# A change to a kernel

A Trainium2 kernel in Tile for eight cores. Each change is traced through the code before it is run; then its result is given, and at the end why.

## The inputs

From the reference program:

~~~python
D_MODEL = 1024
BATCH = 1
SEQ = 1024
DEPTH = 2
N_A_LAYERS = DEPTH // 2
N_B_LAYERS = DEPTH - N_A_LAYERS
CHUNK = 128
GMLP_WIDTH = 2 * D_MODEL
GMLP_GROUPS = 8
N_HEADS = 16
HEAD_DIM = D_MODEL // N_HEADS
D_FF = 4 * D_MODEL
Q_BLOCK = 128
MOD_INIT = 0.5
EPS = 1e-6
kernel_name = "yoco_gmlp_stickbreaking_hybrid"
_drawn_inputs = setup_float32
def setup_float32(seed: int = 0) -> dict:
    key = jax.random.key(0)
    ks = jax.random.split(key, 20)
    D = D_MODEL
    W = GMLP_WIDTH
    def nrm(k, shape, s):
        return jax.random.normal(k, shape, jnp.float32) * s
    return {
        "x": nrm(ks[0], (BATCH, SEQ, D), 1.0),
        "c": nrm(ks[1], (BATCH, D), 1.0),
        "mod_w": nrm(ks[2], (DEPTH, D, 6 * D), MOD_INIT * D ** -0.5),
        "mod_b": nrm(ks[3], (DEPTH, 6 * D), 0.02),
        "norm_g": 1.0 + nrm(ks[4], (DEPTH, 2, D), 0.02),
        "mlp_w_up": nrm(ks[5], (DEPTH, D, D_FF), D ** -0.5),
        "mlp_w_down": nrm(ks[6], (DEPTH, D_FF, D), D_FF ** -0.5),
        "a_w_in": nrm(ks[7], (N_A_LAYERS, D, 2 * W), D ** -0.5),
        "a_v_norm_g": 1.0 + nrm(ks[8], (N_A_LAYERS, W), 0.02),
        "a_w_spatial": nrm(ks[9], (N_A_LAYERS, GMLP_GROUPS, CHUNK, CHUNK), CHUNK ** -0.5),
        "a_b_spatial": 1.0 + nrm(ks[10], (N_A_LAYERS, GMLP_GROUPS, CHUNK), 0.02),
        "a_w_out": nrm(ks[11], (N_A_LAYERS, W, D), W ** -0.5),
        "kv_mod_w": nrm(ks[12], (D, 2 * D), MOD_INIT * D ** -0.5),
        "kv_mod_b": nrm(ks[13], (2 * D,), 0.02),
        "kv_norm_g": 1.0 + nrm(ks[14], (D,), 0.02),
        "kv_w": nrm(ks[15], (D, 2 * D), D ** -0.5),
        "k_norm_g": 1.0 + nrm(ks[16], (HEAD_DIM,), 0.02),
        "b_w_q": nrm(ks[17], (N_B_LAYERS, D, D), D ** -0.5),
        "q_norm_g": 1.0 + nrm(ks[18], (N_B_LAYERS, HEAD_DIM), 0.02),
        "b_w_out": nrm(ks[19], (N_B_LAYERS, D, D), D ** -0.5),
    }
def setup_float32(seed=0):
    import zlib
    import numpy as np
    out = dict(_drawn_inputs(seed))
    spreads = {}
    factors = {'norm_g': 2.775,
     'a_v_norm_g': 8.0,
     'a_b_spatial': 7.583,
     'kv_mod_b': 6.496,
     'kv_norm_g': 8.0,
     'k_norm_g': 8.0,
     'q_norm_g': 8.0}
    for name, (base, spread) in spreads.items():
        noise = np.random.default_rng([zlib.crc32(name.encode()), seed]).standard_normal(out[name].shape)
        drawn = base * np.exp(spread * noise) if base else spread * noise
        out[name] = __import__('jax').numpy.asarray(drawn.astype(out[name].dtype))
    for name, factor in factors.items():
        out[name] = (out[name] * factor).astype(out[name].dtype)
    return out
def setup_inputs():
    return {k: jnp.asarray(v).astype(jnp.bfloat16) for k, v in setup_float32(0).items()}
~~~

## The kernel

This version passes the check below. Parts that the changes do not touch are left out, as marked.

~~~python
from contextlib import ExitStack
import concourse.bass as bass
from concourse import mybir
from concourse.masks import make_identity
ACT = mybir.ActivationFunctionType
ALU = mybir.AluOpType
ENG = mybir.EngineType
BF = mybir.dt.bfloat16
F16 = mybir.dt.float16
F32 = mybir.dt.float32
G = [list(range(8))]
EPS = 1e-6
NEG = -1e30
ALL8 = ("core_a", "core_b", "hbm")
def input_shard_spec():
    return {
        "mlp_w_up": (None, None, ALL8),
        "mlp_w_down": (None, ALL8, None),
        "a_w_spatial": (None, ALL8, None, None),
        "a_b_spatial": (None, ALL8, None),
        "a_v_norm_g": (None, ALL8),
        "a_w_out": (None, ALL8, None),
        "b_w_q": (None, None, ALL8),
        "b_w_out": (None, ALL8, None),
    }
def kernel(tc, ins, outs):
    nc = tc.nc
    out = outs[0]
    pid = nc.sync.partition_id()
    with ExitStack() as es:
        const = es.enter_context(tc.sbuf_pool(name="const", bufs=1))
        wp = es.enter_context(tc.sbuf_pool(name="wp", bufs=1))
        act = es.enter_context(tc.sbuf_pool(name="act", bufs=2))
        mwp_stack = ExitStack()
        mwp = mwp_stack.enter_context(tc.sbuf_pool(name="mwp", bufs=1))
        pp = es.enter_context(tc.psum_pool(name="pp", bufs=4))
        pa = es.enter_context(tc.psum_pool(name="pa", bufs=2))
        def dep(inst, on, sync):
            kind = mybir.DependencyClass.Sync if sync else mybir.DependencyClass.NoSync
            tc.add_manual_dep(inst.ins, on.ins.name,
                              mybir.DependencyInfo(kind, mybir.DependencyReason.DATA), reason="order")
        def rows128(ap):
            return ap.rearrange("(k p) -> k p", p=128)
        def kp(ap):
            return ap.rearrange("(k p) c -> p k c", p=128)
        mw, modb = {}, {}
        def load_mod(i, src, bsrc, n, off, gate=None, pool=mwp, tag=None):
            mw[i] = pool.tile([128, 8, 128 * n], BF, name=f"mw{i}", tag=tag or f"mw{i}")
            modb[i] = const.tile([8, 128], BF, name=f"modb{i}")
            d = nc.sync.dma_start(out=mw[i][:], in_=kp(src)[:, :, bass.ds(pid * (128 * n) + off, 128 * n)])
# ... lines 51 to 87 stand in the diff
        w_out = wp.tile([128, 2, 1024], BF, name="w_out")
        def load_up(l, gate):
            if l == 1:
                up[l] = wp.tile([128, 8, 512], BF, name=f"up{l}")
            dep(nc.sync.dma_start(out=up[l][:], in_=kp(ins["mlp_w_up"][l, :, :])), gate, True)
        def load_dn(l, gate):
            if l == 1:
# ... lines 95 to 108 stand in the diff
        make_identity(nc, ident[:])
        ident16 = const.tile([128, 128], F16, name="ident16")
        onesD = const.tile([128, 128], BF, name="onesD")
        nc.vector.memset(onesD[:], 1.0 / 1024)
        bones = const.tile([128, 128], BF, name="bones")
        nc.vector.memset(bones[:], 0.0)
        for e in range(2):
            nc.vector.memset(bones[64 * e:64 * e + 64, 64 * e:64 * e + 64], 1.0 / 64)
        def mask(name, dt, op, fill, base, cm):
            t = const.tile([128, 128], dt, name=name)
            nc.gpsimd.memset(t[:], 0.0 if fill else 1.0)
            nc.gpsimd.affine_select(out=t[:], in_=t[:], compare_op=op, fill=fill, base=base,
# ... lines 121 to 125 left out
        keep = mask("keep", F16, ALU.is_gt, 0.0, 0, -1)
        nc.gpsimd.tensor_copy(ident16[:], ident[:])
        epsb = const.tile([128, 1], F32, name="epsb")
        nc.vector.memset(epsb[:], EPS)
        def ps_mm(dtype=F32, shape=(128, 512)):
            return pp.tile(list(shape), dtype, name="mm")
        def exchange(dst, src, stream, **word):
            reducing = "reduce" in word
            with tc.collective(replica_groups=G, shared_outs=[dst], shared_ins=[src] if reducing else [],
                               sems=1, stream=stream) as cc:
                inc = cc.remote_dma_broadcast_einops(dst, src, remote_sem=cc.sems[0], **word)
                cc.wait_inc(cc.sems[0], inc, acquire=[dst], acquire_for_writing=[src] if reducing else [])
            return cc.last_trigger
        def allgather(dst, src, stream):
            return exchange(dst, src, stream, repeat="R p f -> S p R f")
        def rscatter(dst, src, stream):
            return exchange(dst, src, stream, reduce="R p (S a) f -> S p (a f)", op=ALU.add, sizes={"S": 8})
        def alltoall(dst, src, stream):
            return exchange(dst, src, stream, rearrange="R p S f -> S p R f")
        def rsqrt(dst, src, scale, w):
            x = act.tile([128, 64], F32, name="rx")[:, 0:w]
            nc.vector.tensor_scalar(x, src, scale, EPS, ALU.mult, ALU.add)
            i = act.tile([128, 64], mybir.dt.int32, name="ri")[:, 0:w]
            nc.vector.tensor_scalar(i, x.bitcast(mybir.dt.int32), 1, None, ALU.arith_shift_right)
            nc.vector.tensor_scalar(i, i, -1.0, 1597463007.0, ALU.mult, ALU.add)
            y = i.bitcast(F32)
            t = act.tile([128, 64], F32, name="rt")[:, 0:w]
            for it in range(3):
                nc.vector.tensor_tensor(t, y, y, ALU.mult)
# ... lines 155 to 173 stand in the diff
            return a[:]
        xT = []
        pending = {0: [], 1: []}
        def absorb(h):
            for kind, t, k0, nk in pending[h]:
                x = xT[h][:, k0:k0 + nk, :].rearrange("p k f -> p (k f)")
                if kind == "fold":
                    nc.vector.tensor_tensor(x, x, t, ALU.add)
                else:
                    ps = ps_mm()
                    for r in range(8):
# ... lines 185 to 205 stand in the diff
                nc.vector.tensor_tensor(own[:], xa[:], s.unsqueeze(2).to_broadcast([128, 8, 64]), ALU.add)
            every = act.tile([128, 8, 512], BF, name="nall")
            trig = allgather(every[:], own[:].rearrange("p k f -> p (k f)"), "AB"[h])
            return every, trig
        cnt = [0]
        def evict_scaled(dst, ps, g, dve_every=2):
            cnt[0] += 1
            if cnt[0] % dve_every:
                nc.scalar.activation(dst, ps, ACT.Copy, scale=g)
            else:
                nc.vector.tensor_scalar(dst, ps, g, None, ALU.mult)
        def rf(t):
            return t.rearrange("p (r f) -> p r f", r=8)
        def project(h, lhs, rhss, gate, pieces=1, a2a=False, hooks={}):
# ... lines 220 to 222 left out
            if a2a:
                recvs = act.tile([128, pieces, 8, 64 * nk], BF, name="recv", tag="hT", bufs=1)
            for k in range(8):
                if k % nk == 0:
                    part = parts[:, k // nk, :, :]
                ps = ps_mm()
# ... lines 229 to 231 left out
                evict_scaled(part[:, :, 64 * kk:64 * kk + 64], rf(ps[:]), gate[:, k:k + 1])
# ... lines 233 to 236 left out
                    else:
                        red = act.tile([128, 64 * nk], BF, name=f"red{nk}")
                        red = red[:]
                        trig = rscatter(red, part, "AB"[h])
                    pending[h].append(("a2a" if a2a else "fold", red, k - kk, nk))
                if k in hooks:
                    hooks[k]()
            return trig
        def mlp(h, l, every, gate, hooks={}, **kw):
            hid = act.tile([128, 4, 512], BF, name="hid")
            for i in range(4):
                ps = ps_mm()
# ... lines 249 to 275 stand in the diff
            vss = mwp.tile([128, 4], F32, name="vss", bufs=2)
            for n2 in range(2):
                ps = ps_mm()
                for n in (2 * n2, 2 * n2 + 1):
                    o = ps[:, 256 * (n % 2):256 * (n % 2) + 256]
                    for k in range(8):
                        nc.tensor.matmul(o, hT[:, k, 128 * n:128 * n + 128], w_in[:, k, 256:512],
                                         start=(k == 0), stop=(k == 7))
                nc.scalar.activation(vg[:, 2 * n2:2 * n2 + 2, :].rearrange("p a b -> p (a b)"), ps[:], ACT.Gelu)
                for n in (2 * n2, 2 * n2 + 1):
                    sq = mwp.tile([128, 256], BF, name="vsq", bufs=2)
                    if n % 2:
                        nc.scalar.activation(sq[:], vg[:, n, :], ACT.Square, accum_out=vss[:, n:n + 1])
                    else:
                        nc.vector.scalar_tensor_tensor(sq[:], vg[:, n, :], 1.0, vg[:, n, :], ALU.mult, ALU.mult,
                                                       accum_out=vss[:, n:n + 1])
            vse = mwp.tile([128, 8, 4], F32, name="vse", bufs=2)
            trig = allgather(vse[:], vss[:], "s")
            gs[h] = dict(vg=vg, vse=vse, hT=hT, u=mwp.tile([128, 2, 512], BF, name="u", bufs=2),
                         uz=mwp.tile([128, 2, 512], BF, name="uz", bufs=2))
            return trig
        def gmlp_u(h, i):
            g = gs[h]
            ps = ps_mm()
            for k in range(8):
# ... lines 301 to 315 stand in the diff
                                     wsn[:, n, :], start=True, stop=True)
                z = mwp.tile([128, 4, 128], F32, name="zg", bufs=2)
                nc.vector.scalar_tensor_tensor(z[:], ps[:].rearrange("p (n t) -> p n t", n=4),
                                               vecs2[:, 8 + i:9 + i],
                                               bsp[:].unsqueeze(1).to_broadcast([128, 4, 128]),
                                               ALU.mult, ALU.add)
                nc.vector.tensor_tensor(g["uz"][:, i, :], z[:].rearrange("p n t -> p (n t)"), g["u"][:, i, :], ALU.mult)
        def gmlp_out(h, **kw):
            uz = gs[h]["uz"]
            return project(h, lambda i, k: w_out[:, i, 128 * k:128 * k + 128], [uz[:, i, :] for i in range(2)],
                           g1_0, **kw)
        qT = const.tile([128, 1024], BF, name="qT")
        kT = const.tile([128, 1024], BF, name="kT")
        vT = const.tile([128, 1032], F32, name="vT")
# ... lines 330 to 372 stand in the diff
            sps = [mwp.tile([128, 8, 512], BF, name=f"sp{e}", tag=("mw1", "sp1")[e]) for e in range(2)]
            for e, j in order:
                c0 = max(0, (j - 4 * h) * 128)
                diag = j >= 4 * h
                z = pa.tile([128, 512], F32, name="az", bufs=3)
                nc.tensor.matmul(z[:, c0:512], kT[64 * e:64 * e + 64, 128 * j:128 * j + 128],
                                 qT[64 * e:64 * e + 64, 512 * h + c0:512 * h + 512],
                                 start=True, stop=not diag)
                if diag:
# ... lines 382 to 389 stand in the diff
            def av(e, j):
                c0, wt = wts.pop((e, j))
                nc.tensor.matmul(po[64 * e:64 * e + 64, c0:512], dv[:, j, 64 * e:64 * e + 64], wt[:, c0:512],
                                 start=(j == nj - 1), stop=(j == 0), skip_group_check=True)
            for n, (e, j) in enumerate(order):
                c0 = max(0, (j - 4 * h) * 128)
                diag = j >= 4 * h
                if j < nj - 1:
                    cp = max(0, (j + 1 - 4 * h) * 128)
                    nc.tensor.matmul(acc[e][:, cp:512], tric[:], sp[e, j + 1][:, cp:512], start=False, stop=False,
                                     skip_group_check=True)
                nc.tensor.matmul(acc[e][:, c0:512], tri[:], sp[e, j][:, c0:512], start=(j == nj - 1), stop=(j == 0),
                                 skip_group_check=True)
                if n >= 2:
                    av(*order[n - 2])
                wt = act.tile([128, 512], F16, name="wt", bufs=4)
                nc.scalar.activation(wt[:, c0:512], acc[e][:, c0:512], ACT.Exp, scale=-1.0)
                if diag:
                    nc.vector.tensor_tensor(wt[:, c0:c0 + 128], wt[:, c0:c0 + 128], keep[:], ALU.mult)
                wts[e, j] = (c0, wt)
            av(*order[-2])
            av(*order[-1])
            oT = act.tile([128, 512], BF, name="oT")
            nc.vector.tensor_tensor(oT[:], po[:], vT[:, 512 * h + 7:512 * h + 519], ALU.add)
            return project(h, lambda i, k: wo[:, k, :], [oT[:]], g1_1)
        def final(h):
            for q in range(2):
                mine = [p for p in pending[h] if p[3] == 4 and p[2] == 4 * q]
                if mine:
                    rest = [p for p in pending[h] if p not in mine]
                    pending[h] = mine
                    absorb(h)
                    pending[h] = rest
                else:
                    absorb(h)
                xb = act.tile([128, 4, 64], BF, name="xb")
                nc.vector.tensor_copy(xb[:], xT[h][:, 4 * q:4 * q + 4, :])
                rows = act.tile([64, 512], BF, name="rows")
                ps = ps_mm(BF, (64, 512))
                for k in range(4):
                    nc.tensor.transpose(ps[:, 128 * k:128 * k + 128], xb[:, k, :], ident[:])
                nc.vector.tensor_copy(rows[:], ps[:])
                fin = act.tile([64, 8, 512], BF, name="fin", tag="nall")
                allgather(fin[:], rows[:], "AB"[h])
# ... lines 434 to 490 stand in the diff
            nc.vector.tensor_copy(wsT[:], wps[:])
            nc.gpsimd.affine_select(out=wsT[:], in_=wsT[:], compare_op=ALU.is_ge, fill=0.0, base=0,
# ... lines 493 to 545 stand in the diff
~~~

## The check

Each version is built for the chip and then run in the instruction-level simulator with its race detector on. The run must end, and the outputs must be finite and agree with the reference within bounds. A version can fail by a data race, a semaphore race, a deadlock, NaN or inf, wrong values, a read of memory that it has not written, or a refusal by the build. The simulator fills memory that was never written with NaN and refuses most reads of bytes that still belong to an earlier tile. Tile gives a tile its slot at its first write; tiles of one tag take their slots in the order in which the code first writes them, while other ready work may be reordered; a deadlock over slots is found when the kernel is built. The race detector takes semaphore waits and drains, with what follows from them, as order. Queue order serves between TensorE's matmuls and transposes, except in the row-tile case below; on another engine it does not order a compute instruction's write after an earlier compute instruction's read, whatever the distance. It also counts as data races, when nothing orders them, two engines on one PSUM bank and 32-partition quadrant, reads included; two matmuls from different row tiles of one tiling mode into one bank and quadrant; and two Pool instructions in which different Q7 cores both read or both write the same 16 partitions, the cores being counted from each operand's start partition. A wait on an engine's compute instruction covers its earlier compute instructions. Most reads of SBUF or PSUM bytes last written under another tensor's name are refused, padding included.

## Change 1, to the kernel above

~~~diff
--- before.py
+++ after.py
@@ -51,37 +51,24 @@
             if gate is not None:
                 dep(d, gate, True)
             nc.sync.dma_start(out=modb[i][0:n, :], in_=rows128(bsrc[bass.ds(pid * (128 * n) + off, 128 * n)]))
-        vec = const.tile([64, 128], BF, name="vec")
-        nc.vector.memset(vec[:], 0.0)
+        cvec = const.tile([8, 128], BF, name="cvec")
+        vec = const.tile([32, 128], BF, name="vec")
+        vec2 = const.tile([32, 128], BF, name="vec2")
         xrow = act.tile([128, 4, 1024], BF, name="xrow", tag="hk", bufs=1)
-        nc.scalar.dma_start(out=vec[0:8, :], in_=rows128(ins["c"][0, :]))
-        load_mod(0, ins["mod_w"][0, :, :], ins["mod_b"][0, :], 2, 0)
-        for n in range(2):
-            nc.scalar.dma_start(out=xrow[:, 2 * n:2 * n + 2, :],
-                                in_=ins["x"][0, 256 * n:256 * n + 256, :].rearrange("(n p) d -> p n d", p=128))
-        nc.scalar.dma_start(out=vec[8:40, :], in_=rows128(ins["norm_g"][:, :, :].flatten()))
         xr = const.tile([128, 1024], BF, name="xr")
-        for h in (1, 0):
-            nc.sync.dma_start(out=xr[64 * h:64 * h + 64, :],
-                              in_=ins["x"][0, bass.ds(pid * 64 + 512 * h, 64), :])
         w_in = wp.tile([128, 8, 512], BF, name="w_in")
         w_in_d = kp(ins["a_w_in"][0, :, :])
-        for s in (1, 0):
-            nc.sync.dma_start(out=w_in[:, :, 256 * s:256 * s + 256],
-                              in_=w_in_d[:, :, bass.ds(pid * 256 + 2048 * s, 256)])
         ws = const.tile([128, 128], BF, name="ws")
-        nc.sync.dma_start(out=ws[:], in_=ins["a_w_spatial"][0, 0, :, :])
         bsp = const.tile([128, 128], BF, name="bsp")
-        nc.sync.dma_start(out=bsp[:], in_=ins["a_b_spatial"][0, 0, :].partition_broadcast(128))
-        vec2 = const.tile([64, 128], BF, name="vec2")
+        def load_x(eng, n):
+            eng.dma_start(out=xrow[:, 2 * n:2 * n + 2, :],
+                          in_=ins["x"][0, 256 * n:256 * n + 256, :].rearrange("(n p) d -> p n d", p=128))
+        nc.scalar.dma_start(out=cvec[:], in_=rows128(ins["c"][0, :]))
+        load_x(nc.scalar, 0)
+        nc.scalar.dma_start(out=vec[:], in_=rows128(ins["norm_g"][:, :, :].flatten()))
         nc.vector.memset(vec2[:], 0.0)
-        nc.sync.dma_start(out=vec2[0:8, :], in_=rows128(ins["kv_norm_g"][:]))
-        nc.sync.dma_start(out=vec2[8:10, :], in_=rows128(ins["a_v_norm_g"][0, :]))
-        for e in range(2):
-            nc.sync.dma_start(out=vec2[10:11, 64 * e:64 * e + 64], in_=ins["k_norm_g"][:].unsqueeze(0))
-            nc.sync.dma_start(out=vec2[11:12, 64 * e:64 * e + 64], in_=ins["q_norm_g"][:, :])
         up, dn = {}, {}
-        wq = wkv = wo = None
+        wqkv = wo = None
         for l in range(1):
             up[l] = wp.tile([128, 8, 512], BF, name=f"up{l}")
             dn[l] = wp.tile([128, 4, 1024], BF, name=f"dn{l}")
@@ -95,14 +82,13 @@
                 dn[l] = wp.tile([128, 4, 1024], BF, name=f"dn{l}")
             dep(nc.sync.dma_start(out=dn[l][:], in_=kp(ins["mlp_w_down"][l, :, :])), gate, True)
         def load_qkv(gate):
-            nonlocal wq, wkv, wo
+            nonlocal wqkv, wo
             w = wp.tile([128, 8, 512], BF, name="wqkvo", tag="w_in")
-            wq, wkv = w[:, :, 384:512], w[:, :, 0:256]
-            wo = w[:, :, 256:384]
-            dep(nc.sync.dma_start(out=wq, in_=kp(ins["b_w_q"][0, :, :])), gate, True)
+            wqkv, wo = w[:, :, 0:384], w[:, :, 384:512]
+            dep(nc.sync.dma_start(out=w[:, :, 256:384], in_=kp(ins["b_w_q"][0, :, :])), gate, True)
             kvd = kp(ins["kv_w"][:, :])
             for s in range(2):
-                nc.sync.dma_start(out=wkv[:, :, 128 * s:128 * s + 128],
+                nc.sync.dma_start(out=w[:, :, 128 * s:128 * s + 128],
                                   in_=kvd[:, :, bass.ds(pid * 128 + 1024 * s, 128)])
             nc.sync.dma_start(out=wo, in_=ins["b_w_out"][0, :, :].rearrange("p (k c) -> p k c", k=8))
         ident = const.tile([128, 128], BF, name="ident")
@@ -155,19 +141,36 @@
                 nc.vector.scalar_tensor_tensor(t, t, -0.5, x, ALU.mult, ALU.mult)
                 y2 = dst if it == 2 else y
                 nc.vector.scalar_tensor_tensor(y2, t, 1.5, y, ALU.add, ALU.mult)
-        def gemv(i, n):
+        def gemv(*groups):
+            tot = sum(n for _, n in groups)
+            i0 = groups[0][0]
             ps = ps_mm(F32, (128, 8))
-            for b in range(n):
-                for k in range(8):
-                    nc.tensor.matmul(ps[:, b:b + 1], mw[i][:, k, 128 * b:128 * b + 128], cT[:, k:k + 1],
-                                     start=(k == 0), stop=False)
-                nc.tensor.matmul(ps[:, b:b + 1], modb[i][0:n, :], ident[0:n, b:b + 1], start=False, stop=True)
-            mine = const.tile([128, n], F32, name=f"mm_{i}")
-            nc.vector.tensor_copy(mine[:], ps[:, 0:n])
-            every = const.tile([128, 8, n], F32, name=f"me_{i}")
+            o = 0
+            for i, n in groups:
+                for b in range(n):
+                    for k in range(8):
+                        nc.tensor.matmul(ps[:, o + b:o + b + 1], mw[i][:, k, 128 * b:128 * b + 128], cT[:, k:k + 1],
+                                         start=(k == 0), stop=False)
+                    nc.tensor.matmul(ps[:, o + b:o + b + 1], modb[i][0:n, :], ident[0:n, b:b + 1],
+                                     start=False, stop=True)
+                o += n
+            mine = const.tile([128, tot], F32, name=f"mm_{i0}")
+            nc.vector.tensor_copy(mine[:], ps[:, 0:tot])
+            every = const.tile([128, 8, tot], F32, name=f"me_{i0}")
             allgather(every[:], mine[:], "s")
-            flat = every[:].rearrange("p r b -> p (r b)")
-            return [flat[:, 8 * v:8 * v + 8] for v in range(n)]
+            def vectors():
+                res, o = [], 0
+                for i, n in groups:
+                    if len(groups) == 1:
+                        flat = every[:].rearrange("p r b -> p (r b)")
+                    else:
+                        t = const.tile([128, 8, n], F32, name=f"mv_{i}")
+                        nc.vector.tensor_copy(t[:], every[:, :, o:o + n])
+                        flat = t[:].rearrange("p r b -> p (r b)")
+                    res += [flat[:, 8 * v:8 * v + 8] for v in range(n)]
+                    o += n
+                return res
+            return vectors
         def scaled(dst_name, sc, g):
             a = const.tile([128, 8], F32, name=dst_name)
             nc.vector.scalar_tensor_tensor(a[:], sc, 1.0, g, ALU.add, ALU.mult)
@@ -185,21 +188,29 @@
                         nc.tensor.matmul(ps[:, 0:64 * nk], ident[:], t[:, r, :], start=(r == 0), stop=(r == 7))
                     nc.vector.tensor_tensor(x, x, ps[:, 0:64 * nk], ALU.add)
             pending[h] = []
-        def norm(h, a=None, s=None):
+        def rsqrt_act(dst, src, scale):
+            nc.scalar.activation(dst, src, ACT.Ln, scale=scale, bias=epsb[:])
+            nc.scalar.activation(dst, dst, ACT.Exp, scale=-0.5)
+        nst = {}
+        def norm_a(h, a=None):
             absorb(h)
             sq = act.tile([128, 8, 64], BF, name="nsq", bufs=1)
             nc.scalar.activation(sq[:], xT[h][:], ACT.Square)
+            xa = None
             if a is not None:
                 xa = act.tile([128, 8, 64], F32, name="nxa", bufs=1)
                 nc.vector.tensor_tensor(xa[:], xT[h][:], a.unsqueeze(2).to_broadcast([128, 8, 64]), ALU.mult)
+            nst[h] = sq, xa
+        def norm_b(h, s=None):
+            sq, xa = nst[h]
             ps = ps_mm(F32, (128, 64))
             for k in range(8):
                 nc.tensor.matmul(ps[:], onesD[:], sq[:, k, :], start=(k == 0), stop=(k == 7))
             rstd = act.tile([128, 64], F32, name="nrstd")
-            rsqrt(rstd[:], ps[:], 1.0, 64)
+            rsqrt_act(rstd[:], ps[:], 1.0)
             rb = rstd[:].unsqueeze(1).to_broadcast([128, 8, 64])
             own = act.tile([128, 8, 64], BF, name="nown")
-            if a is None:
+            if s is None:
                 nc.vector.tensor_tensor(own[:], xT[h][:], rb, ALU.mult)
             else:
                 nc.vector.tensor_tensor(xa[:], xa[:], rb, ALU.mult)
@@ -249,27 +260,13 @@
                 for k in range(8):
                     nc.tensor.matmul(rf(ps[:]), up[l][:, k, 128 * i:128 * i + 128],
                                      every[:, :, 64 * k:64 * k + 64], start=(k == 0), stop=(k == 7))
-                if i % 2:
-                    r = act.tile([128, 512], F32, name="relu")
-                    nc.scalar.activation(r[:], ps[:], ACT.Relu)
-                    nc.scalar.activation(hid[:, i, :], r[:], ACT.Square)
-                else:
-                    r = act.tile([128, 512], F32, name="relu")
-                    nc.scalar.activation(r[:], ps[:], ACT.Relu)
-                    nc.vector.tensor_tensor(hid[:, i, :], r[:], r[:], ALU.mult)
+                r = act.tile([128, 512], F32, name="relu")
+                nc.scalar.activation(r[:], ps[:], ACT.Relu)
+                nc.vector.tensor_tensor(hid[:, i, :], r[:], r[:], ALU.mult)
                 if ("up", i) in hooks:
                     hooks["up", i]()
             return project(h, lambda i, k: dn[l][:, i, 128 * k:128 * k + 128], [hid[:, i, :] for i in range(4)],
                            gate, hooks=hooks, **kw)
-        def modulate(every, a, s, name, on_act=False):
-            hT = act.tile([128, 8, 512], BF, name=name, bufs=1)
-            for k in range(8):
-                src = every[:, :, 64 * k:64 * k + 64]
-                if on_act:
-                    nc.scalar.activation(rf(hT[:, k, :]), src, ACT.Identity, bias=s[:, k:k + 1], scale=a[:, k:k + 1])
-                else:
-                    nc.vector.tensor_scalar(rf(hT[:, k, :]), src, a[:, k:k + 1], s[:, k:k + 1], ALU.mult, ALU.add)
-            return hT
         gs = {}
         def gmlp_v(h, hT):
             vg = mwp.tile([128, 4, 256], BF, name="vg", bufs=2)
@@ -301,15 +298,18 @@
                 nc.tensor.matmul(ps[:], w_in[:, k, 128 * i:128 * i + 128], g["hT"][:, k, :],
                                  start=(k == 0), stop=(k == 7))
             nc.scalar.activation(g["u"][:, i, :], ps[:], ACT.Gelu)
-        def gmlp_z(h):
+        def gmlp_s(h):
             g = gs[h]
             vr = mwp.tile([128, 4], F32, name="vr", bufs=2)
             nc.vector.tensor_reduce(vr[:], g["vse"][:].rearrange("p r n -> p n r"), mybir.AxisListType.X, ALU.add)
             rsqrt(vr[:], vr[:], 1.0 / 2048, 4)
-            wsn = mwp.tile([128, 4, 128], BF, name="wsn", bufs=2)
+            g["wsn"] = wsn = mwp.tile([128, 4, 128], BF, name="wsn", bufs=2)
             for n in range(4):
                 nc.vector.tensor_scalar(wsn[:, n, :], wsT[:], vr[:, n:n + 1], None, ALU.mult)
-            for i in range(2):
+        def gmlp_z(h, i):
+            g = gs[h]
+            wsn = g["wsn"]
+            if True:
                 ps = ps_mm()
                 for n in range(4):
                     nc.tensor.matmul(ps[:, 128 * n:128 * n + 128], g["vg"][:, n, 128 * i:128 * i + 128],
@@ -330,43 +330,64 @@
         dv = const.tile([128, 8, 128], F16, name="dv")
         rk = const.tile([128, 8, 2], F32, name="rk")
         nc.gpsimd.memset(vT[:, 0:8], 0.0)
+        sh1_1 = sc1_1 = g1_1 = sh2_1 = sc2_1 = g2_1 = kv_sh = kv_sc = a1_1 = a2_1 = akv = None
+        bqkv = const.tile([128, 3], F32, name="bqkv")
+        def fold_modulation():
+            hl = const.tile([128, 2, 8, 2], BF, name="hl")
+            for i, s in enumerate((kv_sh, sh1_1)):
+                nc.vector.tensor_copy(hl[:, i, :, 0], s)
+                nc.vector.tensor_tensor(hl[:, i, :, 1], s, hl[:, i, :, 0], ALU.subtract)
+            ps = ps_mm(F32, (128, 3, 2))
+            for i in range(3):
+                for k in range(8):
+                    nc.tensor.matmul(ps[:, i, :], wqkv[:, k, 128 * i:128 * i + 128], hl[:, i // 2, k, :],
+                                     start=(k == 0), stop=(k == 7))
+            nc.vector.tensor_reduce(bqkv[:], ps[:], mybir.AxisListType.X, ALU.add)
+            for k in range(8):
+                nc.vector.tensor_scalar(wqkv[:, k, 0:256], wqkv[:, k, 0:256], akv[:, k:k + 1], None, ALU.mult)
+                nc.vector.tensor_scalar(wqkv[:, k, 256:384], wqkv[:, k, 256:384], a1_1[:, k:k + 1], None, ALU.mult)
         def qkv(h, e):
-            hk = modulate(e, akv, kv_sh, "hk")
-            hq = modulate(e, a1_1, sh1_1, "hT", on_act=True)
-            ps = ps_mm()
-            for k in range(8):
-                nc.tensor.matmul(ps[:], wkv[:, k, 0:128], hk[:, k, :], start=(k == 0), stop=(k == 7))
+            def proj(i):
+                ps = ps_mm()
+                for k in range(8):
+                    nc.tensor.matmul(rf(ps[:]), wqkv[:, k, 128 * i:128 * i + 128], e[:, :, 64 * k:64 * k + 64],
+                                     start=(k == 0), stop=(k == 7))
+                return ps
+            ps = proj(0)
             sqk = act.tile([128, 512], BF, name="qsq")
-            nc.scalar.activation(sqk[:], ps[:], ACT.Square)
-            nc.vector.tensor_copy(kT[:, 512 * h:512 * h + 512], ps[:])
-            pq = ps_mm()
-            for k in range(8):
-                nc.tensor.matmul(pq[:], wq[:, k, :], hq[:, k, :], start=(k == 0), stop=(k == 7))
+            nc.scalar.activation(sqk[:], ps[:], ACT.Square, bias=bqkv[:, 0:1])
+            nc.vector.tensor_scalar(kT[:, 512 * h:512 * h + 512], ps[:], bqkv[:, 0:1], gqk[:], ALU.add, ALU.mult)
+            pq = proj(2)
             sq = act.tile([128, 512], BF, name="qsq")
-            nc.scalar.activation(sq[:], pq[:], ACT.Square)
+            nc.scalar.activation(sq[:], pq[:], ACT.Square, bias=bqkv[:, 2:3])
             ks = ps_mm(F32, (128, 8))
             for n in range(4):
                 nc.tensor.matmul(ks[:, 2 * n:2 * n + 2], sqk[:, 128 * n:128 * n + 128], bones[:, 0:128:64],
                                  start=True, stop=True)
-            rsqrt(rk[:, 4 * h:4 * h + 4, :].rearrange("p a b -> p (a b)"), ks[:], 1.0, 8)
+            rsqrt_act(rk[:, 4 * h:4 * h + 4, :].rearrange("p a b -> p (a b)"), ks[:], 1.0)
+            pv = ps_mm()
+            for k in range(4):
+                nc.tensor.matmul(rf(pv[:]), wqkv[:, k, 128:256], e[:, :, 64 * k:64 * k + 64],
+                                 start=(k == 0), stop=False)
             ss = ps_mm()
             nc.tensor.matmul(ss[:], bones[:], sq[:], start=True, stop=True)
             rs = act.tile([128, 512], F32, name="qrs", bufs=1)
-            nc.scalar.activation(rs[:], ss[:], ACT.Ln, bias=epsb[:])
-            nc.scalar.activation(rs[:], rs[:], ACT.Exp, scale=-0.5)
-            nc.vector.scalar_tensor_tensor(qT[:, 512 * h:512 * h + 512], pq[:], gqk[:], rs[:], ALU.mult, ALU.mult)
-            ps = ps_mm()
-            for k in range(8):
-                nc.tensor.matmul(ps[:], wkv[:, k, 128:256], hk[:, k, :], start=(k == 0), stop=(k == 7))
+            rsqrt_act(rs[:], ss[:], 1.0)
+            for k in range(4, 8):
+                nc.tensor.matmul(rf(pv[:]), wqkv[:, k, 128:256], e[:, :, 64 * k:64 * k + 64],
+                                 start=False, stop=(k == 7))
+            nc.vector.scalar_tensor_tensor(qT[:, 512 * h:512 * h + 512], pq[:], bqkv[:, 2:3], rs[:], ALU.add, ALU.mult)
             o = 8 + 512 * h
-            nc.vector.tensor_copy(vT[:, o:o + 512], ps[:])
+            nc.vector.tensor_scalar(vT[:, o:o + 512], pv[:], bqkv[:, 1:2], None, ALU.add)
             d = act.tile([128, 512], F16, name="dvT", bufs=1)
             nc.vector.tensor_tensor(d[:], vT[:, o - 1:o + 511], vT[:, o:o + 512], ALU.subtract)
-            pt = ps_mm(F16, (128, 4, 128))
-            for n in range(4):
-                nc.tensor.transpose(pt[:, n, :], d[:, 128 * n:128 * n + 128], ident16[:])
-            nc.vector.tensor_copy(dv[:, 4 * h:4 * h + 4, :], pt[:])
-        def attention(h, mid=None):
+            def transpose_dv():
+                pt = ps_mm(F16, (128, 4, 128))
+                for n in range(4):
+                    nc.tensor.transpose(pt[:, n, :], d[:, 128 * n:128 * n + 128], ident16[:])
+                nc.vector.tensor_copy(dv[:, 4 * h:4 * h + 4, :], pt[:])
+            return transpose_dv
+        def attention(h, early, mid):
             nj = 4 * h + 4
             order = [(e, j) for j in range(nj - 1, -1, -1) for e in range(2)]
             sp = {}
@@ -382,8 +403,8 @@
                     nc.tensor.matmul(z[:, c0:c0 + 128], ident[:], negm[:], start=False, stop=True)
                 sp[e, j] = sps[e][:, j, :]
                 nc.scalar.activation(sp[e, j][:, c0:512], z[:, c0:512], ACT.Softplus, scale=rk[:, j, e:e + 1])
-            if mid:
-                mid()
+            early()
+            mid()
             po = pa.tile([128, 512], F32, name="ao", bufs=1)
             acc = [pa.tile([128, 512], F32, name="az", bufs=3) for e in range(2)]
             wts = {}
@@ -434,57 +455,70 @@
                 nc.sync.dma_start(
                     out=out[0, 512 * h:512 * h + 512, 512 * q:512 * q + 512].rearrange("(r f) d -> f r d", f=64),
                     in_=fin[:])
-        with tc.manual_schedule(engines={ENG.PE, ENG.Activation, ENG.DVE}):
-            vps = ps_mm(BF, (128, 64))
-            nc.tensor.transpose(vps[:], vec[:], ident[0:64, 0:64])
+        with tc.manual_schedule(engines={ENG.PE, ENG.Activation, ENG.DVE, ENG.SP}):
+            nc.scalar.preload_act_table_set("natural_log_exp_and_others")
+            load_mod(0, ins["mod_w"][0, :, :], ins["mod_b"][0, :], 2, 0)
+            load_x(nc.sync, 1)
+            nc.sync.dma_start(out=w_in[:, :, 256:512], in_=w_in_d[:, :, bass.ds(pid * 256 + 2048, 256)])
+            for h in (1, 0):
+                nc.sync.dma_start(out=xr[64 * h:64 * h + 64, :],
+                                  in_=ins["x"][0, bass.ds(pid * 64 + 512 * h, 64), :])
+            nc.sync.dma_start(out=w_in[:, :, 0:256], in_=w_in_d[:, :, bass.ds(pid * 256, 256)])
+            nc.sync.dma_start(out=ws[:], in_=ins["a_w_spatial"][0, 0, :, :])
+            nc.sync.dma_start(out=bsp[:], in_=ins["a_b_spatial"][0, 0, :].partition_broadcast(128))
+            nc.sync.dma_start(out=vec2[8:10, :], in_=rows128(ins["a_v_norm_g"][0, :]))
+            cps = ps_mm(BF, (128, 64))
+            nc.tensor.transpose(cps[:, 0:8], cvec[:], ident[0:8, 0:8])
             cT = const.tile([128, 8], BF, name="cT")
-            nc.vector.tensor_copy(cT[:], vps[:, 0:8])
-            vecs = const.tile([128, 64], F32, name="vecs")
+            nc.vector.tensor_copy(cT[:], cps[:, 0:8])
+            mod0 = gemv((0, 2))
+            vps = ps_mm(BF, (128, 32))
+            nc.tensor.transpose(vps[:], vec[:], ident[0:32, 0:32])
+            vecs = const.tile([128, 32], F32, name="vecs")
             nc.vector.tensor_copy(vecs[:], vps[:])
-            sh1_0, sc1_0 = gemv(0, 2)
             def ng(l, i):
-                o = 8 + (2 * l + i) * 8
+                o = (2 * l + i) * 8
                 return vecs[:, o:o + 8]
             xss = const.tile([128, 4], F32, name="xss")
-            for n in range(4):
-                sq = mwp.tile([128, 1024], BF, name="xsq", tag="zg", bufs=2)
-                if n % 2 == 0:
-                    nc.scalar.activation(sq[:], xrow[:, n, :], ACT.Square, accum_out=xss[:, n:n + 1])
+            xrs = const.tile([128, 4], F32, name="xrs")
+            xps = [ps_mm(BF, (128, 2, 512)) for _ in range(4)]
+            for m in range(2):
+                for n in (2 * m, 2 * m + 1):
+                    sq = mwp.tile([128, 1024], BF, name="xsq", tag="zg", bufs=2)
+                    if n % 2 == 0:
+                        nc.scalar.activation(sq[:], xrow[:, n, :], ACT.Square, accum_out=xss[:, n:n + 1])
+                    else:
+                        nc.vector.scalar_tensor_tensor(sq[:], xrow[:, n, :], 1.0, xrow[:, n, :], ALU.mult, ALU.mult,
+                                                       accum_out=xss[:, n:n + 1])
+                rsqrt_act(xrs[:, 2 * m:2 * m + 2], xss[:, 2 * m:2 * m + 2], 1.0 / 1024)
+                for n in (2 * m, 2 * m + 1):
+                    nc.vector.tensor_scalar(xrow[:, n, :], xrow[:, n, :], xrs[:, n:n + 1], None, ALU.mult)
+                    for k in range(8):
+                        nc.tensor.transpose(xps[k // 2][:, k % 2, 128 * n:128 * n + 128],
+                                            xrow[:, n, 128 * k:128 * k + 128], ident[:])
+            sh1_0, sc1_0 = mod0()
+            a1_0 = scaled("a1_0", sc1_0, ng(0, 0))
+            hT0 = act.tile([128, 8, 512], BF, name="hT", bufs=1)
+            for k in range(8):
+                src = xps[k // 2][:, k % 2, :]
+                if k % 5 not in (1, 3):
+                    nc.vector.tensor_scalar(hT0[:, k, :], src, a1_0[:, k:k + 1], sh1_0[:, k:k + 1], ALU.mult, ALU.add)
                 else:
-                    nc.vector.scalar_tensor_tensor(sq[:], xrow[:, n, :], 1.0, xrow[:, n, :], ALU.mult, ALU.mult,
-                                                   accum_out=xss[:, n:n + 1])
-            xps = ps_mm(BF, (128, 8, 128))
-            for k in range(8):
-                nc.tensor.transpose(xps[:, k, :], xr[:, 128 * k:128 * k + 128], ident[:])
-            xrs = const.tile([128, 4], F32, name="xrs")
-            rsqrt(xrs[:], xss[:], 1.0 / 1024, 4)
-            for n in range(4):
-                nc.vector.tensor_scalar(xrow[:, n, :], xrow[:, n, :], xrs[:, n:n + 1], None, ALU.mult)
+                    nc.scalar.activation(hT0[:, k, :], src, ACT.Identity, bias=sh1_0[:, k:k + 1],
+                                         scale=a1_0[:, k:k + 1])
             for h in range(2):
                 t = const.tile([128, 8, 64], F32, name=f"xT{h}")
                 xT.append(t)
-            nc.scalar.copy(xT[1][:], xps[:, :, 64:128])
-            x1, x1_trig = norm(1)
-            nc.scalar.copy(xT[0][:], xps[:, :, 0:64])
-            dep(nc.sync.dma_start(out=w_out[:], in_=kp(ins["a_w_out"][0, :, :])), x1_trig, True)
-            load_mod(1, ins["mod_w"][0, :, :], ins["mod_b"][0, :], 4, 2048)
-            a1_0 = scaled("a1_0", sc1_0, ng(0, 0))
-            hT0 = act.tile([128, 8, 512], BF, name="hT", bufs=1)
-            for k in range(8):
-                ps = ps_mm(BF)
-                for n in range(4):
-                    nc.tensor.transpose(ps[:, 128 * n:128 * n + 128], xrow[:, n, 128 * k:128 * k + 128], ident[:])
-                if k % 2:
-                    nc.vector.tensor_scalar(hT0[:, k, :], ps[:], a1_0[:, k:k + 1], sh1_0[:, k:k + 1], ALU.mult, ALU.add)
-                else:
-                    nc.scalar.activation(hT0[:, k, :], ps[:], ACT.Identity, bias=sh1_0[:, k:k + 1],
-                                         scale=a1_0[:, k:k + 1])
-            vps = ps_mm(BF, (128, 64))
-            nc.tensor.transpose(vps[:], vec2[:], ident[0:64, 0:64])
-            vecs2 = const.tile([128, 64], F32, name="vecs2")
-            nc.vector.tensor_copy(vecs2[:], vps[:])
-            gqk = const.tile([128, 1], F32, name="gqk")
-            nc.vector.scalar_tensor_tensor(gqk[:], vecs2[:, 10:11], 0.125, vecs2[:, 11:12], ALU.mult, ALU.mult)
+            rps = ps_mm(BF, (128, 8, 128))
+            for k in range(8):
+                nc.tensor.transpose(rps[:, k, :], xr[:, 128 * k:128 * k + 128], ident[:])
+            nc.scalar.copy(xT[1][:], rps[:, :, 64:128])
+            norm_a(1, a1_0)
+            x1, x1_trig = norm_b(1, sh1_0)
+            nc.vector.tensor_copy(xT[0][:], rps[:, :, 0:64])
+            load_mod(1, ins["mod_w"][0, :, :], ins["mod_b"][0, :], 4, 2048, gate=x1_trig)
+            nc.sync.dma_start(out=w_out[:], in_=kp(ins["a_w_out"][0, :, :]))
+            vps2 = ps_mm(BF, (128, 32))
             wps = ps_mm(BF, (128, 128))
             nc.tensor.transpose(wps[:], ws[:], ident[:])
             wsT = const.tile([128, 128], BF, name="wsT")
@@ -493,53 +527,70 @@
                                     pattern=[[1, 128]], channel_multiplier=-1)
             vt0 = gmlp_v(0, hT0)
             load_up(0, vt0)
+            nc.sync.dma_start(out=vec2[0:8, :], in_=rows128(ins["kv_norm_g"][:]))
+            for e in range(2):
+                nc.sync.dma_start(out=vec2[10:11, 64 * e:64 * e + 64], in_=ins["k_norm_g"][:].unsqueeze(0))
+                nc.sync.dma_start(out=vec2[11:12, 64 * e:64 * e + 64], in_=ins["q_norm_g"][:, :])
             gmlp_u(0, 0)
             gmlp_u(0, 1)
-            hT1 = modulate(x1, a1_0, sh1_0, "hk")
+            gmlp_s(0)
+            mod1 = gemv((1, 4))
+            hT1 = act.tile([128, 8, 512], BF, name="hk", bufs=1)
+            for k in range(8):
+                nc.vector.tensor_copy(rf(hT1[:, k, :]), x1[:, :, 64 * k:64 * k + 64])
             vt1 = gmlp_v(1, hT1)
             load_mod(2, ins["mod_w"][1, :, :], ins["mod_b"][1, :], 3, 0, gate=vt1, pool=wp, tag="up1")
             load_mod(4, ins["mod_w"][1, :, :], ins["mod_b"][1, :], 3, 3072, pool=wp, tag="dn1")
-            gmlp_z(0)
-            g1_0, sh2_0, sc2_0, g2_0 = gemv(1, 4)
+            nc.tensor.transpose(vps2[:], vec2[:], ident[0:32, 0:32])
+            vecs2 = const.tile([128, 32], F32, name="vecs2")
+            nc.vector.tensor_copy(vecs2[:], vps2[:])
+            gqk = const.tile([128, 1], F32, name="gqk")
+            nc.vector.scalar_tensor_tensor(gqk[:], vecs2[:, 10:11], 0.125, vecs2[:, 11:12], ALU.mult, ALU.mult)
+            gmlp_z(0, 0)
+            gmlp_z(0, 1)
+            g1_0, sh2_0, sc2_0, g2_0 = mod1()
             a2_0 = scaled("a2_0", sc2_0, ng(0, 1))
             gmlp_u(1, 0)
-            p0 = gmlp_out(0)
+            p0 = gmlp_out(0, hooks={4: lambda: gmlp_s(1)})
             load_dn(0, p0)
+            gmlp_z(1, 0)
             gmlp_u(1, 1)
-            gmlp_z(1)
-            p1 = gmlp_out(1)
-            m0, t = norm(0, a2_0, sh2_0)
-            load_mod(3, ins["kv_mod_w"][:, :], ins["kv_mod_b"][:], 2, 0, gate=t, tag="mw0")
+            gmlp_z(1, 1)
             hold = {}
+            def m0():
+                hold["m0"], t = norm_b(0, sh2_0)
+                load_mod(3, ins["kv_mod_w"][:, :], ins["kv_mod_b"][:], 2, 0, gate=t, tag="mw0")
+            gmlp_out(1, hooks={3: lambda: norm_a(0, a2_0), 5: m0})
             def n1():
-                hold["m1"], t = norm(1, a2_0, sh2_0)
+                hold["m1"], t = norm_b(1, sh2_0)
                 load_qkv(t)
-            p0 = mlp(0, 0, m0, g2_0, hooks={("up", 3): n1})
+            p0 = mlp(0, 0, hold["m0"], g2_0, hooks={("up", 1): lambda: norm_a(1, a2_0), ("up", 2): n1})
+            mod2 = gemv((2, 3), (4, 3), (3, 2))
             load_up(1, p0)
+            def q0():
+                hold["q0"], t = norm_b(0)
             def vectors1():
-                hold["mod"] = gemv(2, 3) + gemv(4, 3)
-                hold["kv"] = gemv(3, 2)
-            def q0():
-                hold["q0"], t = norm(0)
-            p1 = mlp(1, 0, hold["m1"], g2_0, hooks={("up", 3): q0, ("up", 2): vectors1})
+                nonlocal sh1_1, sc1_1, g1_1, sh2_1, sc2_1, g2_1, kv_sh, kv_sc, a1_1, a2_1, akv
+                sh1_1, sc1_1, g1_1, sh2_1, sc2_1, g2_1, kv_sh, kv_sc = mod2()
+                a1_1 = scaled("a1_1", sc1_1, ng(1, 0))
+                a2_1 = scaled("a2_1", sc2_1, ng(1, 1))
+                akv = scaled("akv", kv_sc, vecs2[:, 0:8])
+                fold_modulation()
+            p1 = mlp(1, 0, hold["m1"], g2_0, hooks={("up", 2): lambda: norm_a(0), ("up", 3): q0, 2: vectors1})
             load_dn(1, p1)
-            sh1_1, sc1_1, g1_1, sh2_1, sc2_1, g2_1 = hold["mod"]
-            kv_sh, kv_sc = hold["kv"]
-            a1_1 = scaled("a1_1", sc1_1, ng(1, 0))
-            a2_1 = scaled("a2_1", sc2_1, ng(1, 1))
-            akv = scaled("akv", kv_sc, vecs2[:, 0:8])
-            nc.scalar.preload_act_table_set("natural_log_exp_and_others")
-            qkv(0, hold["q0"])
+            tv = qkv(0, hold["q0"])
             def q1():
-                hold["q1"], t = norm(1)
-            attention(0, q1)
-            qkv(1, hold["q1"])
+                norm_a(1)
+                hold["q1"], t = norm_b(1)
+            attention(0, tv, q1)
+            tv = qkv(1, hold["q1"])
             def m0n():
-                hold["m0"], t = norm(0, a2_1, sh2_1)
-            attention(1, m0n)
+                norm_a(0, a2_1)
+                hold["m0"], t = norm_b(0, sh2_1)
+            attention(1, tv, m0n)
             def m1n():
-                hold["m1"], t = norm(1, a2_1, sh2_1)
-            mlp(0, 1, hold["m0"], g2_1, hooks={("up", 3): m1n})
+                hold["m1"], t = norm_b(1, sh2_1)
+            mlp(0, 1, hold["m0"], g2_1, hooks={("up", 2): lambda: norm_a(1, a2_1), ("up", 3): m1n})
             mlp(1, 1, hold["m1"], g2_1, hooks={("up", 3): lambda: final(0)}, pieces=2, a2a=True)
             final(1)
         mwp_stack.close()
~~~

### Trace

1. The hunks in order.
 - Constants: `vec` becomes `[32,128]`, `cvec` `[8,128]` and `vec2` `[32,128]` are declared; most SP loads move into the scheduled block.
 - `load_qkv`: one view `wqkv` (columns 0:384) and `wo` (384:512) of tag `w_in`.
 - `gemv`: several groups in one PSUM tile and one gather; `vectors()` reads later.
 - `norm` splits into `norm_a`/`norm_b`, with `rsqrt_act` (Ln, Exp) on ScalarE.
 - `mlp`: every relu is squared on VectorE. `modulate` is removed.
 - `gmlp_z` splits into `gmlp_s` and `gmlp_z(h, i)`.
 - `fold_modulation`, a new `qkv`, a delayed `transpose_dv`, and `early` in attention.
 - Main block: SP joins the manual schedule; there are four `xps` banks, `rps`, and new hooks.

2. Is every byte of the constant rows written before its transpose? `norm_g` holds 2·2·1024 = 4096 = 32·128 elements, so the DMA fills all of `vec`. `cvec` gets 1024 = 8·128. `nc.vector.memset(vec2[:], 0.0)` covers 32 rows; DMAs then write rows 8:10, 0:8, 10 and 11, all before `nc.tensor.transpose(vps2[:], ...)`. `cps` is 64 wide but only `cps[:, 0:8]` is written and read. `ng` loses its offset 8, matching `vec` without `c`; `vecs2[:, 8+i]`, 10 and 11 keep their rows.

3. `pp` has 4 slots. First writes go `cps`, gemv `ps`, `vps`, then `xps[0..3]`, each `2*512*2` = 2048 bytes, one bank. Can the seven block each other? `cps`, the gemv tile and `vps` are each copied out by VectorE instructions written earlier, so their slots free. At m=0, n=0 the loop k=0..7 first-writes xps 0,0,1,1,2,2,3,3; at m=1, n=3 it fills columns 384:512. `rps` comes after every `xps` read and takes a freed bank. `vps2` is created before `wps` but first written much later, so it takes its slot then, and no early holding occurs.

4. Do two engines meet in one `xps` bank? With `k % 5 not in (1, 3)`, VectorE takes k=0,2,4,5,7 and ScalarE 1,3,6. So k=0 and k=1 read bank `xps[0]` from two engines, and `rps` is read by `nc.scalar.copy` and by `nc.vector.tensor_copy`. The Trainium skill's PSUM page says even read against read collides on one bank and quadrant. Tile's bank tracker serializes same-bank pairs of two engines within a tensor, and manual ordering sets queue order without removing dependencies. Closed by that tracker.

5. Do the grouped vectors land correctly? For `(2,3),(4,3),(3,2)`, tot = 8 and o = 0, 3, 6, inside `(128, 8)`. Each column's group opens with k=0 and ends with the `modb` matmul before the next `start` clears the bank's bits; finished data remain. In `vectors()`, `every[:, :, 0:3]`, `3:6` and `6:8` are copied to `mv_2`, `mv_4`, `mv_3`; rank r, block b flattens to r·n+b, which equals the global block index since each core loads `pid * (128 * n) + off`. The unpacking order sh1, sc1, g1, sh2, sc2, g2, kv_sh, kv_sc agrees.

6. Could SP, now in code order, lock up? Its gated order is mod 1 (`x1_trig`), `w_out`, `up0` (vt0), `vec2` rows, mods 2 and 4 (vt1), `dn0`, mod 3, qkv weights, `up1`, `dn1`, outputs. mod 2 occupies tag `up1`, and `load_up(1, p0)` stands after `mod2 = gemv(...)`, so the reader of `mw[2]` precedes the reuse. `mw[4]` under `dn1` is read there too, before `load_dn(1, p1)`. mod 3 takes `mw0`, last read by the first gemv. `wqkvo` takes `w_in` after `gmlp_u(1, 1)`. Each gate comes from earlier code, so no cycle forms among these lines.

7. Does splitting the norm clobber the one-buffer `nsq` and `nxa`? Sequence: a(1) b(1); a(0) at k=3 and b(0) at k=5 of `gmlp_out(1)`; a(1) at up 1, b(1) at up 2; a(0) at up 2, b(0) at up 3; later pairs likewise. No second `norm_a` falls inside a pair. Each absorb follows the whole project of its half: `pending[0]` from `gmlp_out(0)`, `pending[1]` from `gmlp_out(1)`, and so on to `norm_a(1, a2_1)` after attention(1). With `s` given `xa` exists; `norm_a(0)` and `norm_a(1)` without `a` meet `norm_b` without `s`.

8. `x1` now carries a1_0 and sh1_0, so `hT1` need only copy it. `xrow` and `hT1` share the single `hk` slot; the last `xrow` transposes precede the copy. In `nall`, m1 reuses x1's slot after those copies, q0 reuses m0's after `mlp(0, 0)`, and q1 reuses m1's.

9. Is the folded projection the same function? The intended value is Wᵀ(a·e + s). `hl` holds s as bf16 high part plus remainder; `i // 2` gives 0,0,1, so kv_sh serves k and v and sh1_1 serves q. The `bqkv` matmuls read unscaled weights; the in-place multiplies follow in code and Tile orders that write after the reads. Columns 0:256 get akv, 256:384 get a1_1, and `wo` at 384:512 is untouched. `vectors1` runs at k=2 of `mlp(1, 0)`, before `qkv(0)` and after `n1` loaded the weights.

10. `gqk` moves from qT to kT: `(ps + b) * gqk` against `(pq + b) * rs`. The dot product is unchanged, and `sqk` and `sq` use Square with the same biases before the gain, so both norms are right. The two pointer scalars share fp32, as the Trainium skill's vector pages require.

11. PSUM in `qkv`: ps, pq, ks, pv, then ss as fifth tile of four. ss needs a freed slot, and ps's is freed by the `sqk` and `kT` instructions written before it. qT needs rs from ss while pq keeps its own slot, so nothing is circular. pv's group is split by the ss matmul, but that writes another bank, so its bits survive. `pt` comes after these are read; `early()` runs before any `av`, and `d` is consumed before `qkv(1)` rewrites it.

12. `gmlp_s(0)` and `gmlp_s(1)` each precede their `gmlp_z`; `wsn` has two buffers. `u` part 0 for half 1 is written before `gmlp_z(1, 0)`, and part 1 before `gmlp_z(1, 1)`. `vecs2`, `g1_0` and `a2_0` exist at first use. `rsqrt_act` takes mean square plus eps through Ln, then Exp of −0.5, which stays positive. The collective's issuing engine is not visible in the code.

13. Weighing: SBUF growth is small, with `hl`, `bqkv` and the `mv` tiles against shrunken `vecs`. The riskiest new access is the two-engine reading of `xps[k // 2]`, closed by Tile's same-bank serialization; next is SP order over tag `up1`, closed by the gemv standing before `load_up(1, p0)`. No fault was found, so the forecast is a pass, with residual doubt over the unseen collective engine.

Verdict before the run: it passes the check (chance of passing: 82 in 100).

### Result

The version passed the check.

## Why change 1 passed

A near version read memory that it had not written, or went out of bounds:

~~~text
concourse.bass_interp.WorkerFailure: Worker process crashed during simulation: 1 (exit code 1), 2 (exit code 1), 3 (exit code 1), 4 (exit code 1), 5 (exit code 1), 7 (exit code 1), 8 (exit code 1)
Worker 1 raised RuntimeError: Attempt to read data for sbuf tensor u_534 (id: 80) accessed memory that's uninitialized
(The other workers' errors are in this exception's `raised`, and on stderr.)
~~~

From that version to this one:

~~~diff
--- before.py
+++ after.py
@@ -307,8 +307,8 @@
             for n in range(4):
                 nc.vector.tensor_scalar(wsn[:, n, :], wsT[:], vr[:, n:n + 1], None, ALU.mult)
-        def gmlp_z(h):
+        def gmlp_z(h, i):
             g = gs[h]
             wsn = g["wsn"]
-            for i in range(2):
+            if True:
                 ps = ps_mm()
                 for n in range(4):
@@ -547,5 +547,6 @@
             gqk = const.tile([128, 1], F32, name="gqk")
             nc.vector.scalar_tensor_tensor(gqk[:], vecs2[:, 10:11], 0.125, vecs2[:, 11:12], ALU.mult, ALU.mult)
-            gmlp_z(0)
+            gmlp_z(0, 0)
+            gmlp_z(0, 1)
             g1_0, sh2_0, sc2_0, g2_0 = mod1()
             a2_0 = scaled("a2_0", sc2_0, ng(0, 1))
@@ -553,6 +554,7 @@
             p0 = gmlp_out(0, hooks={4: lambda: gmlp_s(1)})
             load_dn(0, p0)
-            gmlp_z(1)
+            gmlp_z(1, 0)
             gmlp_u(1, 1)
+            gmlp_z(1, 1)
             hold = {}
             def m0():
~~~

The spot on which the two versions part is half 1 of the gated unit, because its second `u` slice is made late: `gmlp_u(1, 0)`, then `gmlp_out(0, ...)`, and only afterwards `gmlp_u(1, 1)`. `gmlp_z(h, i)` reads `g["u"][:, i, :]` for one `i`, and the order `gmlp_z(1, 0)`, `gmlp_u(1, 1)`, `gmlp_z(1, 1)` puts each slice's write, `nc.scalar.activation(g["u"][:, i, :], ps[:], ACT.Gelu)`, before its read.

In the near version `gmlp_z(1)` ran `for i in range(2)` before `gmlp_u(1, 1)`, so its trip `i = 1` read columns of `u` that no instruction had yet written. The message names exactly that tensor, `u_534`, as uninitialized. Half 0 was safe in both forms, since `gmlp_u(0, 0)` and `gmlp_u(0, 1)` both precede its reads.

The deciding rule comes from the check and the message: a read traced before any write has no write to wait for, and the simulator refuses most reads of unwritten SBUF or PSUM bytes, this one of `u` included. The sync waits that Tile derives follow the code's order and cannot move a later write ahead of it.

On a chip. No chip run of this version is shown, and a pass in the simulator leaves that open.

The trace in hindsight. The forecast was right. Step 12 decided it: part 0 before `gmlp_z(1, 0)`, part 1 before `gmlp_z(1, 1)`, which is the line pair the near version lacked. Step 13 ranks "`xps[k // 2]`" as the "riskiest new access" and does not weigh the `u` slices, on which the near version failed. Step 3's "the seven" is a correct count: `cps`, the gemv tile, `vps` and four `xps`. The pass settles, for the simulator, the doubts over SP order, the shared `xps` banks and the unseen collective engine. Step 4 rested on the bank tracker, and steps 6 and 13 on lines or engines not printed in full.

To carry over. When a helper that loops over slices is split so that producers and consumers interleave, list for each half and slice the call that writes it and the call that reads it, in code order.
